# A change to a kernel

A Trainium2 kernel in raw Bass. Each change is traced through the code before it is run; then its result is given, and at the end why.

## The inputs

From the reference program:

~~~python
D_MODEL = 1024
BATCH = 1
SEQ = 1024
DEPTH = 1
MEM_LEN = 256
ROPE_THETA = 10000.0
MAX_POS_OFFSET = 1024
RET_HEADS = 4
RET_DK = 64
RET_DV = 64
RET_CHUNK = 128
RET_W = RET_HEADS * RET_DV
SGU_GROUPS = 4
SGU_DIM = 64
SGU_CHUNK = 128
SGU_W = SGU_GROUPS * SGU_DIM
MLA_HEADS = 8
MLA_Q_RANK = 256
MLA_KV_RANK = 128
MLA_NOPE = 64
MLA_ROPE = 32
MLA_V = 64
MLA_W = MLA_HEADS * MLA_V
ATTN_BLOCK = 128
D_MIX = RET_W + SGU_W + MLA_W
IN_COLS = 4 * RET_W + 2 * SGU_W + MLA_Q_RANK + MLA_KV_RANK + MLA_ROPE
XA_HEADS = 4
XA_DIM = 128
XA_W = XA_HEADS * XA_DIM
N_EXPERTS = 16
N_GROUPS = 4
EXPERTS_PER_GROUP = N_EXPERTS // N_GROUPS
TOP_K = 2
D_EXPERT = 256
DEEPNORM_ALPHA = (2 * DEPTH) ** 0.25
DEEPNORM_BETA = (8 * DEPTH) ** -0.25
LN_EPS = 1e-5
kernel_name = 'hybrid_retention_sgu_mla_moe'
~~~

The reference program's inputs, by name, type and shape:

~~~text
x: float32 [1, 1024, 1024]
mem: float32 [1, 256, 1024]
positions: int32 [1, 1024]
w_in: float32 [1, 1024, 1952]
w_out: float32 [1, 1024, 1024]
sgu_ln_g: float32 [1, 256]
sgu_ln_b: float32 [1, 256]
sgu_w: float32 [1, 4, 128, 128]
sgu_b: float32 [1, 4, 128]
mla_q_norm_g: float32 [1, 256]
mla_w_uq: float32 [1, 256, 768]
mla_kv_norm_g: float32 [1, 128]
mla_w_ukv: float32 [1, 128, 1024]
xa_wq: float32 [1, 1024, 512]
xa_wk: float32 [1, 1024, 512]
xa_wv: float32 [1, 1024, 512]
xa_wo: float32 [1, 512, 1024]
ln_mix_g: float32 [1, 1024]
ln_mix_b: float32 [1, 1024]
ln_xa_g: float32 [1, 1024]
ln_xa_b: float32 [1, 1024]
ln_moe_g: float32 [1, 1024]
ln_moe_b: float32 [1, 1024]
router_w: float32 [1024, 16]
router_bias: float32 [16]
expert_w_gate: float32 [1, 16, 1024, 256]
expert_w_up: float32 [1, 16, 1024, 256]
expert_w_down: float32 [1, 16, 256, 1024]
~~~

## The kernel

This version passes the check below. Parts that the changes do not touch are left out, as marked.

~~~python
import math
import concourse.bass as bass
import numpy as np
from concourse import mybir
f32 = mybir.dt.float32
f32r = mybir.dt.float32r
i32 = mybir.dt.int32
bf16 = mybir.dt.bfloat16
ACT = mybir.ActivationFunctionType
ALU = mybir.AluOpType
AX = mybir.AxisListType
P = 128
S, D = 1024, 1024
NT = S // P
KD = D // P
MEM = 256
RH, RD = 4, 64
RW = RH * RD
SG, SD = 4, 64
SW = SG * SD
MH, NOPE, ROPE, MV = 8, 64, 32, 64
MQ = NOPE + ROPE
QR, KVR = 256, 128
MW = MH * MV
XH, XD = 4, 128
XW = XH * XD
# ... lines 27 to 35 left out
MLA_SCALE = MQ ** -0.5
# ... lines 37 to 42 left out
C_ID, C_MASK, C_DEC, C_QDEC, C_INNER, C_ST, C_FREQ, C_TRI = 0, 128, 256, 768, 1024, 1280, 1282, 1346
# ... lines 44 to 46 left out
KEYS_EARLY = 2
# ... lines 48 to 72 left out
def over(ap, shape):
    return ap.broadcast_to(shape)
def project(nc, k):
# ... lines 76 to 101 left out
    EARLY, LATE = slice(0, HALF), slice(HALF, S)
    w_loaded = [k.sem(f"w_loaded{i}") for i in range(RAWW)]
    small_loaded = k.sem("small_loaded")
# ... lines 105 to 114 left out
    var_ready = k.sem("var_ready")
    rstd_ready = k.sem("rstd_ready")
# ... lines 117 to 124 stand in the diff
        def slice_free(eng, c, s):
            if c and s < KD - 1:
# ... lines 127 to 137 left out
        def _(sp):
            for c in range(4):
                for s in range(KD):
# ... lines 141 to 152 left out
                    if n == 2:
                        sp.dma_start(k.cst[:], A["cst"]).then_inc(small_loaded, 16)
                        sp.dma_start(posi[:], A["positions"]).then_inc(small_loaded, 16)
                if c == 0:
                    sp.dma_start(gsg[:], over(A["sgu_ln_g"], [P, SW])).then_inc(norm_loaded, 16)
                    sp.dma_start(bsg[:], over(A["sgu_ln_b"], [P, SW])).then_inc(norm_loaded, 16)
# ... lines 159 to 162 left out
            sp.dma_start(k.sgb[:], A["sgu_bT"]).then_inc(k.up_loaded, 16)
            sp.dma_start(k.wuq[:], A["w_uq"].rearrange("(k p) n -> p k n", p=P)).then_inc(k.up_loaded, 16)
            sp.dma_start(k.wukv[:], A["w_ukv"]).then_inc(k.up_loaded, 16)
            sp.dma_start(k.wsg[:], A["sgu_wT"]).then_inc(k.up_loaded, 16)
        @block.scalar
        def _(act):
            def split_w(c, s):
# ... lines 170 to 173 left out
                act.activation(whi[:, s, 0:w], wraw[:, s, 0:w], ACT.Copy).then_inc(w_hi_done, 1)
            def split_late(s):
                act.wait_ge(x_late_loaded[s % RAWX], 16 * (s // RAWX + 1))
                act.activation(xhi[:, s, LATE], xraw[:, s % RAWX, LATE], ACT.Copy).then_inc(x_late_hi_done, 1)
            for s in range(KD):
                act.wait_ge(x_loaded[s % RAWX], 16 * (s // RAWX + 1))
                act.activation(xhi[:, s, EARLY], xraw[:, s % RAWX, EARLY], ACT.Copy).then_inc(x_hi_done, 1)
# ... lines 181 to 190 left out
            for u, (c, t) in enumerate(units):
# ... lines 192 to 194 left out
                if c == CH_VG:
                    act.activation(k.rv[:, t, :], ps[:, b, 0:RW], ACT.Copy).then_inc(act_part, 1)
                    if t >= 2:
                        act.wait_ge(unit_taken, u - 1)
                    act.activation(xraw[:, t % 2, 0:RW], ps[:, b, RW:2 * RW], ACT.Tanh, scale=0.5).then_inc(act_part, 1)
                elif c == CH_UV:
                    act.activation(k.su[:, t, :], ps[:, b, 0:SW], ACT.Copy).then_inc(act_part, 1)
                elif c == CH_LAT:
                    if t:
                        act.wait_ge(act_part, 2 * t)
                    act.activation(junk[:, 0:QR], ps[:, b, 0:QR], ACT.Square, accum_out=ssq[:, t, 0:1]).then_inc(act_part, 1)
                    act.wait_ge(act_part, 2 * t + 1)
                    act.activation(junk[:, 0:KVR], ps[:, b, QR:QR + KVR], ACT.Square, accum_out=ssq[:, t, 1:2]).then_inc(act_part, 1)
        @block.tensor
        def _(pe):
            def part(u, s):
                c, t = units[u]
# ... lines 212 to 228 left out
            pe.wait_ge(x_late_lo_done, KD)
            for u in range(BANKS, len(units)):
# ... lines 231 to 236 stand in the diff
            def link(ins):
                chain[0] += 1
# ... lines 239 to 246 left out
            def reduce_angles(s):
# ... lines 248 to 251 left out
                if s == 2:
                    dve.wait_ge(small_loaded, 32)
                    link(dve.tensor_copy(posf[:], posi[:]))
                    freq = k.cst[:, None, C_FREQ:C_FREQ + NF]
                    link(dve.tensor_tensor(ang[:], over(posf[:, :, None], [P, NT, NF]), over(freq, [P, NT, NF]), ALU.mult))
# ... lines 257 to 267 left out
            def prepare_weights():
# ... lines 269 to 271 left out
                last.then_inc(k.up_ready, 1)
                dve.tensor_scalar(k.wukv[:], k.wukv[:], k.gkv[:, 0:1], None, ALU.mult).then_inc(k.up_ready, 1)
                dve.tensor_tensor(k.wsg[:], k.wsg[:], over(k.cst[:, None, C_TRI:C_TRI + P], [P, SG, P]), ALU.mult)\
                   .then_inc(k.up_ready, 1)
# ... lines 276 to 291 left out
            for u, (c, t) in enumerate(units):
# ... lines 293 to 333 left out
                else:
                    dve.wait_ge(act_part, 3 * NT + 2 * t + 2)
                    dve.scalar_tensor_tensor(k.sg[:, t, :], xraw[:, t % 2, 0:RW], 1.0, ps[:, b, RW:2 * RW], ALU.add, ALU.mult)\
                       .then_inc(unit_taken, 1)
        @block.gpsimd
        def _(pool):
# ... lines 340 to 345 left out
            for t in range(NT):
                pool.wait_ge(act_part, 2 * t + 2)
                link(pool.tensor_scalar(ssq[:, t, 0:1], ssq[:, t, 0:1], 1.0 / QR, EPS, ALU.mult, ALU.add))
                link(pool.tensor_scalar(ssq[:, t, 1:2], ssq[:, t, 1:2], 1.0 / KVR, EPS, ALU.mult, ALU.add))
# ... lines 350 to 352 left out
            for t in range(NT):
                pool.wait_ge(var_ready, t + 1)
# ... lines 355 to 360 stand in the diff
    qkt = at("qk_T", 188, [P, 2, 4 * P])
    wuq, wukv, wsg, sgb = k.wuq, k.wukv, k.wsg, k.sgb
    sc = at("ret_scores", 204, [P, RH, P])
    qdt = at("ret_qd", 206, [P, 2 * P])
    mv4 = at("ret_mv", 10.25, [P, RH, 2])
    st4 = at("ret_stat", 10.375, [P, RH, 6])
    rs4 = at("ret_rstd", 10.5, [P, RH])
    half4 = at("ret_half", 10.5625, [P, RH])
    ve4 = at("ret_var", 10.625, [P, RH])
    state = at("ret_state", 10.75, [P, 2, 2 * RD])
    qtok = at("q_tok", 89, [P, 2, MH, MQ])
    ta = at("mla_rope_a", 95, [P, MH, ROPE])
    tb = at("mla_rope_b", 96, [P, MH, ROPE])
    kd = at("ret_kd", 97, [P, 2, RH, RD])
    on = at("ret_on", 99, [P, RH, RD])
# ... lines 376 to 383 stand in the diff
    kv_sum = k.sem("kv_sum")
    out_sum = k.sem("out_sum")
    kn_sum = k.sem("kn_sum")
    q_t = k.sem("q_t")
    lat_copied = k.sem("lat_copied")
    qk_copied = k.sem("qk_copied")
# ... lines 390 to 393 left out
    kr_copied = k.sem("kr_copied")
# ... lines 395 to 398 left out
    rstd_ready = k.ret_rstd_ready = k.sem("rstd_ready2")
    out_taken = k.sem("out_taken")
    state_made = k.sem("state_made")
# ... lines 402 to 410 stand in the diff
            sp.dma_start(k.mem_early[:], A["memT"].rearrange("(s p) n -> p s n", p=P)).then_inc(k.early_loaded, 16)
            wk = A["xa_wk"].rearrange("(s p) n -> p s n", p=P)
            for h in range(KEYS_EARLY):
                sp.dma_start(k.wk_early[h][:], wk[:, :, h * XD:(h + 1) * XD]).then_inc(k.early_loaded, 16)
# ... lines 415 to 434 stand in the diff
                    pe.wait_ge(state_zeroed, 1)
                    pe.wait_ge(k.up_ready, 3)
                pe.wait_ge(lat_copied, t + 1)
                if t:
                    pe.wait_ge(v_copied, t)
                pe.matmul(ps[:, 2, :], lat[:, b, QR:QR + KVR], wukv[:, MW:2 * MW], start=True, stop=True).then_inc(v_sum, 1)
                pe.wait_ge(qk_copied, t + 1)
                if t:
                    pe.wait_ge(kn_copied, 2 * t)
                    pe.wait_ge(state_made, t)
# ... lines 445 to 499 stand in the diff
                act.wait_ge(v_sum, t + 1)
# ... lines 501 to 519 stand in the diff
            chain = [0]
            def link(ins):
                chain[0] += 1
                ins.then_inc(dve_chain, 1)
                dve.wait_ge(dve_chain, chain[0])
            dve.memset(state[:], 0.0).then_inc(state_zeroed, 1)
            for t in range(NT):
# ... lines 527 to 533 stand in the diff
                    dve.wait_ge(out_sum, t)
                dve.tensor_tensor(qdt[:], qkt[:, b, 0:2 * P], cst[:, C_QDEC:C_QDEC + 2 * P], ALU.mult).then_inc(qd_made, 1)
# ... lines 536 to 546 stand in the diff
                    last = dve.tensor_tensor(tb[:, 4 * j:4 * j + 4, :], x[:, j], sb_, ALU.mult)
                link(last)
                if t >= 2:
                    dve.wait_ge(q_t, t - 1)
                dve.tensor_tensor(qtok[:, b, :, NOPE:NOPE + 16], ta[:, :, 0:16], tb[:, :, 16:32], ALU.subtract)
# ... lines 552 to 576 stand in the diff
                    link(dve.scalar_tensor_tensor(k.mixA[:, t, 0:RW], on[:].rearrange("p h d -> p (h d)"), 0.5, k.sg[:, t, :],
# ... lines 578 to 584 stand in the diff
            chain = [0]
            def link(ins):
# ... lines 587 to 590 left out
            for t in range(NT):
                if t >= 2:
                    pool.wait_ge(kv_sum, t - 1)
                if t + 1 < NT:
                    pool.tensor_tensor(kd[:, t % 2].rearrange("p h d -> p (h d)"), k.qk[:, t, RW:2 * RW],
                                       cst[:, C_INNER:C_INNER + RW], ALU.mult).then_inc(kd_made, 1)
                pool.wait_ge(var_ready, t + 1)
                link(pool.tensor_scalar(ve4[:, :, None], mv4[:, :, 1:2], EPS, None, ALU.add))
                if t:
                    pool.wait_ge(out_taken, t)
                pool.tensor_tensor(rs4[:], ve4[:], half4[:], ALU.pow).then_inc(rstd_ready, 1)
def mix_out(nc, k, sps, others, rinv, done):
    at, A, cst = k.at, k.dram, k.cst
# ... lines 604 to 614 left out
    ident = cst[:, C_ID:C_ID + P]
# ... lines 616 to 618 left out
    keys_sum, keys_taken = k.sem("keys_sum"), k.sem("keys_taken")
# ... lines 620 to 628 left out
    scored, pv_done, (probs_copied, probs_all), o_taken, gated = (done[n] for n in ("scored", "values", "probs_copied", "taken", "gated"))
    tps = sps
    acc = others
    k.mix_last = acc[NT % 2][:].rearrange("p j c -> p (j c)"), g, b, summed, taken
    class Mix:
        @staticmethod
        def sync(sp):
# ... lines 636 to 638 left out
            sp.dma_start(g[:], over(A["ln_mix_g"], [P, D])).then_inc(loaded, 16)
            sp.dma_start(b[:], over(A["ln_mix_b"], [P, D])).then_inc(loaded, 16)
# ... lines 641 to 643 left out
            sp.wait_ge(keys_sum, XH - KEYS_EARLY)
# ... lines 645 to 651 left out
        def turn(pe, t):
            if t == 0:
                pe.wait_ge(gated, 1)
                pe.wait_ge(keys_taken, 1)
# ... lines 656 to 665 left out
        def first_key(pe):
            pe.wait_ge(k.mem_loaded, 16 * (1 + XH - KEYS_EARLY))
            for s in range(KD):
                last = pe.matmul(sps[:, 0, 0, 0:MEM], k.wk_late[0][:, s, :], k.memT[:, s, :], start=(s == 0), stop=(s == KD - 1))
            last.then_inc(keys_sum, 1)
        @staticmethod
        def tensor(pe):
# ... lines 673 to 677 left out
            last.then_inc(keys_sum, 1)
            for t in range(NT):
                if 2 <= t + 1 < NT:
                    Mix.turn(pe, t + 1)
                if t == 1:
                    pe.wait_ge(keys_taken, XH - KEYS_EARLY)
# ... lines 684 to 699 left out
        def split_high(act, s):
            if s == 0:
                act.wait_ge(*scored)
                act.wait_ge(k.w_out_loaded, 16 * KD)
            act.activation(whi[:, s, :], wraw[:, s, :], ACT.Copy).then_inc(w_hi, 1)
# ... lines 705 to 718 left out
        def key_out(dve, u):
            dve.wait_ge(keys_sum, u + 1)
            src = acc[0][:, 0, 0:MEM] if u else sps[:, 0, 0, 0:MEM]
            dve.tensor_copy(k.xkT[:, KEYS_EARLY + u, :], src).then_inc(keys_taken, 1)
# ... lines 723 to 727 left out
        def scale(dve, t):
            dve.wait_ge(mix_t, t + 1)
            dve.tensor_tensor(tps[:, t % 2, 1, :], k.mixB[:, t, :], tps[:, t % 2, 1, :], ALU.mult).then_inc(m_normed, 1)
# ... lines 731 to 768 left out
        def gpsimd(pool):
# ... lines 770 to 774 left out
            def widen(t):
# ... lines 776 to 778 left out
                pool.tensor_copy(wide[t % 2][:].rearrange("p (h d) -> p h d", d=MV), over(rinv[:, t, :, None], [P, MH, MV])).then_inc(wide_made, 1)
# ... lines 780 to 790 left out
def attend(nc, k):
    at, A, cst = k.at, k.dram, k.cst
# ... lines 793 to 795 left out
    rsum = at("row_sum", 28.0625, [P, NT, MH])
    rinv = at("row_inv", 28.5, [P, NT, MH])
    zeros = at("zeros", 185, [P, ROW])
    k_hi = at("k_hi", 30, [P, MH, S], f32r)
    q_hi = at("q_hi", 189.25, [P, 2, MH, P], f32r)
    k_lo = at("k_lo", 105, [P, MH, S], f32r)
    q_lo = at("q_lo", 137, [P, NT, MH, P], f32r)
    SPLIT = 3
    ident = cst[:, C_ID:C_ID + P]
    units = [(i, h) for i in range(NT) for h in range(0, MH, 2 if i < 4 else 1)]
    older = len(k.used)
# ... lines 807 to 811 left out
    pT_copied_act = k.sem("pT_copied_act")
    pv_done = k.sem("pv_done")
# ... lines 814 to 824 stand in the diff
            nc.Block() as block:
        mix = mix_out(nc, k, sps, (tps, ops), rinv, dict(scored=(scored, len(units)), values=(pv_done, len(units)), probs_copied=((pT_copied, pT_copied_act), len(units)),
                                                   taken=o_taken, gated=ret_gated))
        @block.sync
        def _(sp):
# ... lines 830 to 833 left out
            sp.wait_ge(keys_taken, KEYS_EARLY)
# ... lines 835 to 837 left out
            for h in range(KEYS_EARLY, XH):
                sp.dma_start(k.wk_late[h - KEYS_EARLY][:], wk[:, :, h * XD:(h + 1) * XD]).then_inc(k.mem_loaded, 16)
            for s in range(KD):
                sp.wait_ge(scored, units.index((s + 1, 0)) if s + 1 < NT else len(units))
                sp.dma_start(k.w_out_raw[:, s, :], A["w_out"][s * P:(s + 1) * P, :]).then_inc(k.w_out_loaded, 16)
            mix.sync(sp)
# ... lines 844 to 847 left out
        def _(pe):
            def scores(u):
# ... lines 850 to 852 left out
                if i == SPLIT:
                    pe.wait_ge(k_old_lo_made, units[u][1] // 2 + 1)
                if i >= SPLIT and units[u][1] == 0:
                    pe.wait_ge(q_lo_made, i - SPLIT + 1)
                    pe.wait_ge(k_lo_made, i - SPLIT + 1)
# ... lines 858 to 866 left out
            def turn(u):
                pe.wait_ge(exps, 2 * (u + 1))
                if u == 0:
                    pe.wait_ge(keys_taken, KEYS_EARLY)
                for j, (h, a, z) in enumerate(parts(u)):
                    if u:
                        pe.wait_ge(pT_copied if j == 0 else pT_copied_act, u)
                    for m in range(z - a):
                        last = pe.transpose(tps[:, j, m * P:(m + 1) * P], prob[:, u % 2, j, m * P:(m + 1) * P], ident)
                    last.then_inc(p_t, 1)
            def values(u):
                i, h0 = units[u]
# ... lines 879 to 883 left out
                if u == units.index((1, 0)):
                    pe.wait_ge(ret_normed, 1)
                for m in range(i + 1):
                    for h in (h0, h0 + 1):
                        r = slice(MV * (h % 2), MV * (h % 2) + MV)
                        src = probT[:, u % 2, h - h0, m * P:(m + 1) * P] if n == 1 else probT[:, (u + h - h0) % 2, m // 4, (m % 4) * P:(m % 4 + 1) * P]
                        last = pe.matmul(ops[r, i % 2, (h // 2) * P:(h // 2 + 1) * P], k.v[:, m, h * MV:(h + 1) * MV], src,
# ... lines 891 to 905 stand in the diff
                scores(u)
                if 3 <= u < one + 3:
# ... lines 908 to 912 left out
            mix.first_key(pe)
# ... lines 914 to 916 left out
            mix.turn(pe, 0)
            values(n - 2)
            mix.tensor(pe)
# ... lines 920 to 926 stand in the diff
                act.activation(k_hi[0:MQ, :, tok], k.kT[0:MQ, :, tok], ACT.Copy).then_inc(k_hi_made, 1)
            def queries_high(t):
# ... lines 929 to 935 stand in the diff
                    _, a, z = parts(v)[1]
                    act.wait_ge(p_t, 2 * (v + 1))
                    if v >= 2:
                        act.wait_ge(pv_done, v - 1)
                    act.activation(probT[:, v % 2, 1, 0:(z - a) * P], tps[:, 1, 0:(z - a) * P], ACT.Copy).then_inc(pT_copied_act, 1)
                if u < len(units):
                    i, h = units[u]
# ... lines 943 to 947 left out
                    else:
                        act.activation(prob[:, u % 2].rearrange("p j n -> p (j n)")[:, 0:(i + 1) * P],
                                       sps[:, u % 2].rearrange("p j n -> p (j n)")[:, 0:(i + 1) * P], ACT.Exp,
# ... lines 951 to 963 stand in the diff
                        keys_high(units[u][0] + 1)
                    if units[u][1] == 4:
                        queries_high(units[u][0] + 1)
            mix.scalar(act)
        @block.vector
        def _(dve):
# ... lines 970 to 974 left out
            def take(i):
                dve.wait_ge(pv_done, units.index((i + 1, 0)) if i + 1 < NT else len(units))
                link(dve.reciprocal(rinv[:, i, :], rsum[:, i, :]))
                dve.tensor_copy(k.mixB[:, i, :], ops[:, i % 2, :]).then_inc(o_taken, 1)
# ... lines 979 to 985 stand in the diff
                dve.scalar_tensor_tensor(k.mixA[:, NT - 1, 0:RW], on[:].rearrange("p h d -> p (h d)"), 0.5, k.sg[:, NT - 1, :],
                                         ALU.mult, ALU.mult).then_inc(ret_gated, 1)
            for u in range(len(units) + 2):
                if u == 2:
                    end_retention()
                if u < len(units):
                    i, h = units[u]
# ... lines 993 to 995 left out
                    link(dve.tensor_tensor(d, d, over(cst[:, None, C_MASK:C_MASK + P], [P, d.shape[1], P]), ALU.add))
# ... lines 997 to 1002 left out
                if u == len(units):
                    mix.key_out(dve, 0)
                if u >= 2:
# ... lines 1006 to 1010 left out
                    dve.tensor_copy(probT[:, v % 2, 0, 0:(z - a) * P], tps[:, 0, 0:(z - a) * P]).then_inc(pT_copied, 1)
                    if units[v][0] and v == units.index((units[v][0], 0)) + 1:
                        take(units[v][0] - 1)
            mix.scale(dve, 0)
            for s in range(2):
                mix.split_low(dve, s)
            mix.rest(dve, 0)
            take(NT - 1)
            mix.vector(dve)
# ... lines 1020 to 1026 stand in the diff
            def queries_low(t):
                pool.wait_ge(q_hi_made, t - SPLIT + 1)
# ... lines 1029 to 1044 stand in the diff
            mix.gpsimd(pool)
def cross_attend(nc, k):
    at, A, cst = k.at, k.dram, k.cst
# ... lines 1048 to 1055 left out
    qtok = at("xq_tok", 85, [P, XW])
    qT = at("xqT", 87, [P, XH, P])
    prob = at("xprob", 20, [P, XH, MEM])
# ... lines 1059 to 1103 left out
    ident = cst[:, C_ID:C_ID + P]
# ... lines 1105 to 1117 left out
    with nc.psum_tensor("x_tps", [P, 2, 512], f32) as tps, nc.psum_tensor("x_qps", [P, 512], f32) as qps, \
            nc.psum_tensor("x_sps", [P, 2, 512], f32) as sps, nc.psum_tensor("x_ops", [P, 512], f32) as ops, \
            nc.psum_tensor("x_acc", [P, 2, 512], f32) as acc, nc.Block(no_gpsimd_drain=True) as block:
# ... lines 1121 to 1123 left out
        def _(sp):
# ... lines 1125 to 1128 left out
            sp.dma_start(rb[:], over(A["router_bias"], [P, NE])).then_inc(loaded, 16)
            sp.wait_ge(v_sum, 2)
            sp.dma_start(g[:], over(A["ln_xa_g"], [P, D])).then_inc(loaded, 16)
            sp.dma_start(b[:], over(A["ln_xa_b"], [P, D])).then_inc(loaded, 16)
            sp.wait_ge(w_lo, XH)
            sp.dma_start(k.e_dn[:], A["w_dn"][0].rearrange("s p n -> p s n")).then_inc(k.dn_loaded, 16)
            sp.dma_start(k.g3[:], over(A["ln_moe_g"], [P, D])).then_inc(k.gains_loaded, 16)
            sp.dma_start(k.b3[:], over(A["ln_moe_b"], [P, D])).then_inc(k.gains_loaded, 16)
# ... lines 1137 to 1315 left out
        def _(act):
            def x_high(t):
# ... lines 1318 to 1320 left out
                act.activation(xhi[:].rearrange(flat), tps[:].rearrange(flat), ACT.Copy).then_inc(x_hi, 1)
            def copy_x2(t):
# ... lines 1323 to 1325 left out
                act.activation(x2T[:].rearrange("p s c -> p (s c)"), tps[:].rearrange(flat), ACT.Copy).then_inc(x2_copied, 1)
            def negated(t):
                act.wait_ge(logit, t + 1)
                act.activation(neg_exp[:, t, :], qps[:, 0:NE], ACT.Exp, scale=-1.0).then_inc(neg_done, 1)
            x_high(0)
            act.wait_ge(k.wq_loaded, 16)
            for s in range(KD):
                act.activation(k.wq_hi[:, s, :], k.wq_raw[:, s, :], ACT.Copy).then_inc(q_hi, 1)
            for t in range(NT + 1):
                if t:
# ... lines 1336 to 1338 left out
                    act.activation(probT[:].rearrange(flat), tps[:].rearrange(flat), ACT.Copy).then_inc(pT_taken, 1)
                if t < NT:
                    act.wait_ge(q_sum, t + 1)
                    act.activation(qtok[:], qps[:], ACT.Copy, scale=XA_SCALE).then_inc(q_taken, 1)
                if t:
# ... lines 1344 to 1346 left out
                    act.activation(ohi[:].rearrange(flat), ops[:], ACT.Copy).then_inc(o_hi, 1)
                if t < NT:
                    act.wait_ge(q_t, t + 1)
                    act.activation(qT[:].rearrange(flat), qps[:], ACT.Copy).then_inc(qT_taken, 1)
# ... lines 1351 to 1363 left out
                if t == 0:
                    for s in range(XH):
                        act.wait_ge(o_loaded, 16 * XH)
                        act.activation(k.xwo_hi[:, s, :], rawo[:, s, :], ACT.Copy).then_inc(w_hi, 1)
# ... lines 1368 to 1562 left out
def experts(nc, k):
    at, A, cst = k.at, k.dram, k.cst
# ... lines 1565 to 1591 left out
    ident = cst[:, C_ID:C_ID + P]
# ... lines 1593 to 1622 left out
    with nc.psum_tensor("rowsT_ps", [P, 3, 512], f32) as tps, nc.psum_tensor("h_ps", [P, 2, 512], f32) as hps, \
            nc.psum_tensor("y_ps", [P, 3, 512], f32) as yps, nc.Block(no_gpsimd_drain=True) as block:
# ... lines 1625 to 1896 left out
def overflow(nc, k):
    at, A, cst = k.at, k.dram, k.cst
# ... lines 1899 to 1906 left out
    ident = cst[:, C_ID:C_ID + P]
# ... lines 1908 to 1925 left out
    with nc.psum_tensor("ovT_ps", [P, 2, 512], f32) as tps, nc.psum_tensor("ov_h_ps", [P, 512], f32) as hps, \
            nc.psum_tensor("ov_y_ps", [P, 2, 512], f32) as yps, nc.Block(no_gpsimd_drain=True) as block:
# ... lines 1928 to 2030 left out
def program(nc, A, upto=99):
# ... lines 2032 to 2034 left out
    k.sem = nc.alloc_semaphore
    k.cst = at("constants", 0, [P, C_COLS])
    k.sin = at("sin", 6, [P, NT, NF])
    k.cos = at("cos", 8, [P, NT, NF])
    k.qk = at("qk", 12, [P, NT, 2 * RW])
    k.rv = at("rv", 28, [P, NT, RW])
    k.sg = at("sg", 36, [P, NT, RW])
    k.su = at("su", 44, [P, NT, SW])
    k.sv = at("sv", 52, [P, NT, SW])
    k.cq = at("cq", 60, [P, NT, QR])
    k.ckv = at("ckv", 68, [P, NT, KVR])
    k.kr = at("kr", 72, [P, NT, ROPE])
    k.mixA = at("mix_ret_sgu", 73, [P, NT, RW + SW])
    k.mixB = at("mix_mla", 89, [P, NT, MW])
    k.kT = at("mla_kT", 105, [P, MH, S])
    k.qT = at("mla_qT", 137, [P, NT, MH, P])
# ... lines 2051 to 2053 left out
    k.wukv = at("w_ukv", 198, [P, 2 * MW])
    k.wsg = at("sgu_wT", 202, [P, SG, P])
    k.gq, k.gkv, k.sgb = at("q_norm_g", 10, [P, 2]), at("kv_norm_g", 10.0625, [P, 1]), at("sgu_bias", 10.125, [P, SG])
    k.up_loaded, k.up_ready = k.sem("up_loaded"), k.sem("up_ready")
# ... lines 2058 to 2065 left out
    k.xkT, k.xv = at("xkT", 6, [P, XH, MEM]), at("xv", 16, [P, 2, XW])
    k.mem_early = at("mem_early", 60, [P, KD, MEM])
    k.wk_early = [at(f"xa_wk_early{h}", (68, 52)[h], [P, KD, XD]) for h in range(KEYS_EARLY)]
    k.early_loaded = k.sem("early_loaded")
# ... lines 2070 to 2083 left out
    used = []
    for i, f in enumerate(phases[:upto]):
        def sem(name):
            used.append(nc.alloc_semaphore(name))
            return used[-1]
        k.sem, k.used = sem, used
# ... lines 2090 to 2130 left out
~~~

## The check

Each version is built for the chip and then run in the instruction-level simulator with its race detector on. The run must end, and the outputs must be finite and agree with the reference within bounds. A version can fail by a data race, a semaphore race, a deadlock, NaN or inf, wrong values, a read of memory that it has not written, or a refusal by the build. The simulator fills memory that was never written with NaN and refuses most reads of bytes that still belong to an earlier tile.

## Change 1, to the kernel above

~~~diff
--- before.py
+++ after.py
@@ -117,8 +117,11 @@
     pool_chain = k.sem("pool_chain")
     angles = k.sem("angles")
     tables = k.sem("tables")
-    with nc.psum_tensor("unit_ps", [P, 4, 512], f32) as ps, \
+    ident = k.cst[:, C_ID:C_ID + P]
+    k.lat_t, k.qk_t = k.sem("lat_t"), k.sem("qk_t")
+    with nc.psum_tensor("unit_ps", [P, 4, 512], f32) as ps, nc.psum_tensor("ahead_ps", [P, 4, 512], f32) as ahead, \
             nc.Block() as block:
+        k.ahead = ahead
         units = [(c, t) for c in (CH_QK, CH_LAT, CH_UV, CH_VG) for t in range(NT)]
         order = [CH_QK, CH_LAT, CH_UV, CH_VG]
         BANKS = 4
@@ -231,6 +234,11 @@
                 pe.wait_ge(unit_taken, u - BANKS + 1)
                 for s in range(KD):
                     part(u, s)
+            pe.wait_ge(small_loaded, 32)
+            turn_latents(pe, k, ahead[:, 0, :], 0, ident)
+            turn_ret(pe, k, ahead[:, 1, :], 0, ident)
+            pe.wait_ge(k.up_ready, 3)
+            gate_tiles(pe, k, ahead[:, 3, :], 0)
         @block.vector
         def _(dve):
             chain = [0]
@@ -355,6 +363,21 @@
                 link(pool.tensor_scalar(mv[:, 1:2], mv[:, 1:2], EPS, None, ALU.add))
                 pool.wait_ge(unit_taken, 2 * NT + t)
                 pool.tensor_tensor(rs[:, 0:1], mv[:, 1:2], halfs[:, 0:1], ALU.pow).then_inc(rstd_ready, 1)
+def turn_latents(pe, k, bank, t, ident):
+    for j in range(QR // P):
+        pe.transpose(bank[:, j * P:(j + 1) * P], k.cq[:, t, j * P:(j + 1) * P], ident)
+    pe.transpose(bank[:, QR:QR + KVR], k.ckv[:, t, :], ident)
+    pe.transpose(bank[0:ROPE, 3 * P:4 * P], k.kr[:, t, :], ident).then_inc(k.lat_t, 1)
+def turn_ret(pe, k, bank, t, ident):
+    for j in range(4):
+        last = pe.transpose(bank[:, j * P:(j + 1) * P], k.qk[:, t, j * P:(j + 1) * P], ident)
+    last.then_inc(k.qk_t, 1)
+def gated(t):
+    return (t % 2 * SG // 2 + x for x in range(SG // 2))
+def gate_tiles(pe, k, bank, t):
+    two = slice(t - t % 2, t - t % 2 + 2)
+    for x, g in enumerate(gated(t)):
+        pe.matmul(bank[:, RW + x * 2 * SD:RW + (x + 1) * 2 * SD], k.wsg[:, g, :], k.sv[:, two, g * SD:(g + 1) * SD], start=True, stop=True)
 def prepare(nc, k):
     at, A, cst = k.at, k.dram, k.cst
     lat = at("lat_T", 185, [P, 2, QR + KVR])
@@ -376,8 +399,9 @@
     ident = cst[:, C_ID:C_ID + P]
     HD = 4 * MQ
     state_zeroed = k.sem("state_zeroed")
-    lat_t = k.sem("lat_t")
-    qk_t = k.sem("qk_t")
+    lat_t, qk_t = k.lat_t, k.qk_t
+    k.early_sum = k.sem("early_keys_sum")
+    Q = 0
     v_sum = k.sem("v_sum")
     q_sum = k.sem("q_sum")
     sc_sum = k.sem("sc_sum")
@@ -402,9 +426,11 @@
     kd_made = k.sem("kd_made")
     dve_chain = k.sem("chain2")
     pool_chain = k.sem("pool_chain2")
-    with nc.psum_tensor("banks2", [P, 8, 512], f32) as ps, \
+    with nc.psum_tensor("banks2", [P, 4, 512], f32) as ps, \
             nc.Block() as block:
-        k.ret_last = on, mv4, rs4, ps
+        lat_ps, qk_ps, kv_ps, out_ps = (k.ahead[:, j, :] for j in range(4))
+        sc_ps = ps[:, 3, :], kv_ps
+        k.ret_last = on, mv4, rs4, out_ps
         @block.sync
         def _(sp):
             sp.wait_ge(lat_t, NT)
@@ -415,20 +441,11 @@
         @block.tensor
         def _(pe):
             def latents_T(t):
-                if t:
-                    pe.wait_ge(kr_copied, t)
-                pe.transpose(ps[:, 0, 0:P], k.cq[:, t, 0:P], ident)
-                pe.transpose(ps[:, 0, P:2 * P], k.cq[:, t, P:2 * P], ident)
-                pe.transpose(ps[:, 0, 2 * P:3 * P], k.ckv[:, t, :], ident)
-                pe.transpose(ps[0:ROPE, 0, 3 * P:4 * P], k.kr[:, t, :], ident).then_inc(lat_t, 1)
+                pe.wait_ge(kr_copied, t)
+                turn_latents(pe, k, lat_ps, t, ident)
             def ret_T(t):
-                if t:
-                    pe.wait_ge(qk_copied, t)
-                for j in range(4):
-                    last = pe.transpose(ps[:, 1, j * P:(j + 1) * P], k.qk[:, t, j * P:(j + 1) * P], ident)
-                last.then_inc(qk_t, 1)
-            latents_T(0)
-            ret_T(0)
+                pe.wait_ge(qk_copied, t)
+                turn_ret(pe, k, qk_ps, t, ident)
             for t in range(NT):
                 b = t % 2
                 if t == 0:
@@ -445,55 +462,59 @@
                 for h in (0, 2, 1, 3):
                     r = slice(RD * (h % 2), RD * (h % 2) + RD)
                     q, kk = (qkt[r, b, (j + h // 2) * P:(j + h // 2 + 1) * P] for j in (0, 2))
-                    o = ps[:, 5 + h % 2, (h % 2) * 2 * P + (h // 2) * P:(h % 2) * 2 * P + (h // 2 + 1) * P]
+                    o = sc_ps[h % 2][:, (h % 2) * 2 * P + (h // 2) * P:(h % 2) * 2 * P + (h // 2 + 1) * P]
                     last = pe.matmul(o, kk, q, start=True, stop=True)
                 last.then_inc(sc_sum, 1)
                 if t:
                     pe.wait_ge(out_taken, t)
-                for g in range(SG):
-                    pe.matmul(ps[:, 7, RW + g * SD:RW + (g + 1) * SD], wsg[:, g, :],
-                              k.sv[:, t, g * SD:(g + 1) * SD], start=True, stop=True)
+                    gate_tiles(pe, k, out_ps, t)
                 if t:
                     pe.wait_ge(qT_copied, 2 * t)
                 for j in range(2):
                     for s in range(QR // P):
-                        last = pe.matmul(ps[:, 3 + j, 0:HD], lat[:, b, s * P:(s + 1) * P],
+                        last = pe.matmul(ps[:, Q + j, 0:HD], lat[:, b, s * P:(s + 1) * P],
                                          wuq[:, s, j * HD:(j + 1) * HD], start=(s == 0), stop=(s == QR // P - 1))
                 last.then_inc(q_sum, 1)
                 pe.wait_ge(sc_decayed, t + 1)
                 pe.wait_ge(qd_made, t + 1)
                 for j in range(2):
-                    pe.matmul(ps[:, 7, j * P:(j + 1) * P], qdt[:, j * P:(j + 1) * P], state[:, j, :], start=True, stop=False)
+                    pe.matmul(out_ps[:, j * P:(j + 1) * P], qdt[:, j * P:(j + 1) * P], state[:, j, :], start=True, stop=False)
                     for h in (2 * j, 2 * j + 1):
-                        last = pe.matmul(ps[:, 7, h * RD:(h + 1) * RD], sc[:, h, :], k.rv[:, t, h * RD:(h + 1) * RD],
+                        last = pe.matmul(out_ps[:, h * RD:(h + 1) * RD], sc[:, h, :], k.rv[:, t, h * RD:(h + 1) * RD],
                                          start=False, stop=(h == 2 * j + 1))
                 last.then_inc(out_sum, 1)
                 if t + 1 < NT:
                     pe.wait_ge(kd_made, t + 1)
                     for j in range(2):
-                        last = pe.matmul(ps[:, 6, j * P:(j + 1) * P],
+                        last = pe.matmul(kv_ps[:, j * P:(j + 1) * P],
                                          kd[:, b, 2 * j:2 * j + 2, :].rearrange("p h d -> p (h d)"),
                                          k.rv[:, t, j * P:(j + 1) * P], start=True, stop=True)
                     last.then_inc(kv_sum, 1)
                     latents_T(t + 1)
                     ret_T(t + 1)
                 for j in range(4):
-                    last = pe.matmul(ps[:, 5, j * P:(j + 1) * P], wukv[:, j * P:(j + 1) * P],
+                    last = pe.matmul(sc_ps[0][:, j * P:(j + 1) * P], wukv[:, j * P:(j + 1) * P],
                                      lat[:, b, QR:QR + KVR], start=True, stop=True)
                 last.then_inc(kn_sum, 1)
                 pe.wait_ge(q_rotated, t + 1)
                 for h in range(MH):
-                    last = pe.transpose(ps[0:MQ, 3 + h // 4, (h % 4) * P:(h % 4 + 1) * P], qtok[:, b, h, :], ident)
+                    last = pe.transpose(ps[0:MQ, Q + h // 4, (h % 4) * P:(h % 4 + 1) * P], qtok[:, b, h, :], ident)
                 last.then_inc(q_t, 1)
+            pe.wait_ge(k.early_loaded, 16 * (1 + KEYS_EARLY))
+            pe.wait_ge(lat_copied, NT)
+            pe.wait_ge(kr_copied, NT)
+            for s in range(KD):
+                last = pe.matmul(lat_ps[:, 0:MEM], k.wk_early[0][:, s, :], k.mem_early[:, s, :], start=(s == 0), stop=(s == KD - 1))
+            last.then_inc(k.early_sum, 1)
         @block.scalar
         def _(act):
             def copy_latents(t):
                 act.wait_ge(lat_t, t + 1)
-                act.activation(lat[:, t % 2, :], ps[:, 0, 0:QR + KVR], ACT.Copy).then_inc(lat_copied, 1)
+                act.activation(lat[:, t % 2, :], lat_ps[:, 0:QR + KVR], ACT.Copy).then_inc(lat_copied, 1)
                 act.wait_ge(qk_t, t + 1)
                 if t >= 2:
                     act.wait_ge(qd_made, t - 1)
-                act.activation(qkt[:, t % 2, :], ps[:, 1, :], ACT.Copy).then_inc(qk_copied, 1)
+                act.activation(qkt[:, t % 2, :], qk_ps, ACT.Copy).then_inc(qk_copied, 1)
             copy_latents(0)
             for t in range(NT):
                 tok = slice(t * P, (t + 1) * P)
@@ -501,19 +522,19 @@
                 act.activation(k.v[:, t, :], ps[:, 2, :], ACT.Copy).then_inc(v_copied, 1)
                 act.wait_ge(q_sum, t + 1)
                 act.activation(qtok[:, t % 2, :, 0:NOPE].rearrange("p (j h) d -> p j h d", j=2),
-                               ps[:, 3:5, 0:HD].rearrange("p j (h d) -> p j h d", d=MQ)[:, :, :, 0:NOPE], ACT.Copy)\
+                               ps[:, Q:Q + 2, 0:HD].rearrange("p j (h d) -> p j h d", d=MQ)[:, :, :, 0:NOPE], ACT.Copy)\
                    .then_inc(qn_copied, 1)
                 if t + 1 < NT:
                     copy_latents(t + 1)
                 act.wait_ge(kn_sum, t + 1)
                 for j in range(2):
                     act.activation(k.kT[0:NOPE, j:MH:2, tok],
-                                   ps[NOPE * j:NOPE * (j + 1), 5, :].rearrange("p (h t) -> p h t", t=P), ACT.Copy)\
+                                   sc_ps[0][NOPE * j:NOPE * (j + 1), :].rearrange("p (h t) -> p h t", t=P), ACT.Copy)\
                        .then_inc(kn_copied, 1)
                 act.wait_ge(q_t, t + 1)
                 for j in range(2 if t + 1 < NT else 1):
                     act.activation(k.qT[0:MQ, t, 4 * j:4 * j + 4, :],
-                                   ps[0:MQ, 3 + j, :].rearrange("p (h t) -> p h t", t=P), ACT.Copy, scale=MLA_SCALE)\
+                                   ps[0:MQ, Q + j, :].rearrange("p (h t) -> p h t", t=P), ACT.Copy, scale=MLA_SCALE)\
                        .then_inc(qT_copied, 1)
         @block.vector
         def _(dve):
@@ -527,7 +548,7 @@
                 b = t % 2
                 tok = slice(t * P, (t + 1) * P)
                 dve.wait_ge(lat_copied, t + 1)
-                dve.tensor_copy(k.kT[NOPE:MQ, :, tok], over(ps[0:ROPE, 0:1, 3 * P:4 * P], [ROPE, MH, P]))\
+                dve.tensor_copy(k.kT[NOPE:MQ, :, tok], over(lat_ps[0:ROPE, None, 3 * P:4 * P], [ROPE, MH, P]))\
                    .then_inc(kr_copied, 1)
                 dve.wait_ge(qk_copied, t + 1)
                 if t:
@@ -536,11 +557,11 @@
                 dve.wait_ge(sc_sum, t + 1)
                 decay = cst[:, C_DEC:C_DEC + RH * P].rearrange("p (h n) -> p h n", n=P)
                 for j in range(2):
-                    last = dve.tensor_tensor(sc[:, j:RH:2, :], ps[:, 5 + j, 2 * P * j:2 * P * (j + 1)].rearrange("p (h n) -> p h n", n=P),
+                    last = dve.tensor_tensor(sc[:, j:RH:2, :], sc_ps[j][:, 2 * P * j:2 * P * (j + 1)].rearrange("p (h n) -> p h n", n=P),
                                              decay[:, j:RH:2, :], ALU.mult)
                 last.then_inc(sc_decayed, 1)
                 dve.wait_ge(qn_copied, t + 1)
-                x = ps[:, 3:5, 0:HD].rearrange("p j (h d) -> p j h d", d=MQ)[:, :, :, NOPE:MQ]
+                x = ps[:, Q:Q + 2, 0:HD].rearrange("p j (h d) -> p j h d", d=MQ)[:, :, :, NOPE:MQ]
                 for j in range(2):
                     cb, sb_ = (over(z[:, t:t + 1, 32:64], [P, 4, ROPE]) for z in (k.cos, k.sin))
                     dve.tensor_tensor(ta[:, 4 * j:4 * j + 4, :], x[:, j], cb, ALU.mult)
@@ -552,25 +573,27 @@
                 dve.tensor_tensor(qtok[:, b, :, NOPE + 16:MQ], tb[:, :, 0:16], ta[:, :, 16:32], ALU.add).then_inc(q_rotated, 1)
                 dve.wait_ge(out_sum, t + 1)
                 for h in range(RH):
-                    last = dve.bn_stats(st4[:, h, :], ps[:, 7, h * RD:(h + 1) * RD])
+                    last = dve.bn_stats(st4[:, h, :], out_ps[:, h * RD:(h + 1) * RD])
                 link(last)
                 for h in range(RH):
                     last = dve.bn_aggr(mv4[:, h, :], st4[:, h, :])
                 last.then_inc(var_ready, 1)
-                for g in range(SG):
-                    dve.scalar_tensor_tensor(k.mixA[:, t, RW + g * SD:RW + (g + 1) * SD], ps[:, 7, RW + g * SD:RW + (g + 1) * SD],
-                                             sgb[:, g:g + 1], k.su[:, t, g * SD:(g + 1) * SD], ALU.add, ALU.mult)
+                two = slice(t - b, t - b + 2)
+                for x, g in enumerate(gated(t)):
+                    dve.scalar_tensor_tensor(k.mixA[:, two, RW + g * SD:RW + (g + 1) * SD],
+                                             out_ps[:, RW + x * 2 * SD:RW + (x + 1) * 2 * SD].rearrange("p (t d) -> p t d", t=2),
+                                             sgb[:, g:g + 1], k.su[:, two, g * SD:(g + 1) * SD], ALU.add, ALU.mult)
                 if t + 1 < NT:
                     dve.wait_ge(kv_sum, t + 1)
                     for h in range(RH):
                         r = slice(RD * (h % 2), RD * (h % 2) + RD)
-                        blk = ps[r, 6, (h // 2) * P + RD * (h % 2):(h // 2) * P + RD * (h % 2) + RD]
+                        blk = kv_ps[r, (h // 2) * P + RD * (h % 2):(h // 2) * P + RD * (h % 2) + RD]
                         st = state[r, h // 2, r]
                         last = dve.scalar_tensor_tensor(st, st, cst[r, C_ST + h // 2:C_ST + h // 2 + 1], blk, ALU.mult, ALU.add)
                     last.then_inc(state_made, 1)
                     dve.wait_ge(rstd_ready, t + 1)
                     for h in range(RH):
-                        last = dve.tensor_scalar(on[:, h, :], ps[:, 7, h * RD:(h + 1) * RD], mv4[:, h, 0:1], rs4[:, h:h + 1],
+                        last = dve.tensor_scalar(on[:, h, :], out_ps[:, h * RD:(h + 1) * RD], mv4[:, h, 0:1], rs4[:, h:h + 1],
                                                  ALU.subtract, ALU.mult)
                     last.then_inc(out_taken, 1)
                     dve.wait_ge(out_taken, t + 1)
@@ -578,7 +601,7 @@
                                                   ALU.mult, ALU.mult))
                 else:
                     dve.wait_ge(q_t, NT)
-                    dve.tensor_scalar(k.qT[0:MQ, t, 4:8, :], ps[0:MQ, 4, :].rearrange("p (h t) -> p h t", t=P), MLA_SCALE, None, ALU.mult)\
+                    dve.tensor_scalar(k.qT[0:MQ, t, 4:8, :], ps[0:MQ, Q + 1, :].rearrange("p (h t) -> p h t", t=P), MLA_SCALE, None, ALU.mult)\
                        .then_inc(qT_copied, 1)
         @block.gpsimd
         def _(pool):
@@ -814,11 +837,11 @@
     o_taken = k.sem("o_taken")
     dve_chain, zeroed = k.sem("chain3"), k.sem("zeroed")
     ret_normed, ret_gated = k.sem("ret_normed"), k.sem("ret_gated")
-    keys_sum, keys_taken = k.sem("early_keys_sum"), k.sem("early_keys_taken")
+    keys_sum, keys_taken = k.early_sum, k.sem("early_keys_taken")
     k_hi_made, q_hi_made, q_lo_made, k_lo_made, k_old_lo_made = (
         k.sem(n) for n in ("k_hi_made", "q_hi_made", "q_lo_made", "k_lo_made", "k_old_lo_made"))
     on, mv4, rs4, ret_ps = k.ret_last
-    nc.clear_and_free_semaphores([s for s in k.used[:older] if s is not k.ret_rstd_ready and s is not k.early_loaded])
+    nc.clear_and_free_semaphores([s for s in k.used[:older] if s not in (k.ret_rstd_ready, k.early_loaded, k.early_sum)])
     with nc.psum_tensor("s_ps", [P, 2, 2, 512], f32) as sps, \
             nc.psum_tensor("t_ps", [P, 2, 512], f32) as tps, \
             nc.psum_tensor("o_ps", [P, 2, 512], f32) as ops, \
@@ -891,15 +914,12 @@
                                          start=(m == 0), stop=(m == i))
                 last.then_inc(pv_done, n)
             def early_keys(h):
-                if h == 0:
-                    pe.wait_ge(k.early_loaded, 16 * (1 + KEYS_EARLY))
                 for s in range(KD):
                     last = pe.matmul(tps[:, h, 0:MEM], k.wk_early[h][:, s, :], k.mem_early[:, s, :], start=(s == 0), stop=(s == KD - 1))
                 last.then_inc(keys_sum, 1)
             n = len(units)
             one = units.index((4, 0))
             scores(0)
-            early_keys(0)
             scores(1)
             early_keys(1)
             for u in range(2, n):
@@ -920,7 +940,7 @@
         @block.scalar
         def _(act):
             def keys_high(t):
-                if t == 0:
+                if t == SPLIT:
                     act.wait_ge(ret_gated, 1)
                     act.wait_ge(keys_taken, KEYS_EARLY)
                 tok = slice(t * P, (t + 1) * P)
@@ -929,7 +949,7 @@
                 if t - 2 >= SPLIT:
                     act.wait_ge(scored, units.index((t - 1, 0)))
                 act.activation(q_hi[0:MQ, t % 2], k.qT[0:MQ, t], ACT.Copy).then_inc(q_hi_made, 1)
-            early = {3: 0, 4: 1, 5: 2, 7: SPLIT}
+            early = {3: SPLIT, 5: 0, 6: 1, 7: 2}
             for u in range(len(units) + 2):
                 if u >= 2:
                     v = u - 2
@@ -951,13 +971,15 @@
                                        bias=nmx[:, u % 2, 0:1], accum_out=rsum[:, i, h:h + 1]).then_inc(exps, 2)
                 if u < KEYS_EARLY:
                     act.wait_ge(keys_sum, u + 1)
-                    act.activation(k.xkT[:, u, :], tps[:, u, 0:MEM], ACT.Copy).then_inc(keys_taken, 1)
-                if u == len(units):
-                    for s in range(3):
+                    act.activation(k.xkT[:, u, :], (tps if u else k.ahead)[:, u, 0:MEM], ACT.Copy).then_inc(keys_taken, 1)
+                if u == len(units) - 1:
+                    for s in range(2):
                         mix.split_high(act, s)
+                if u == len(units) + 1:
+                    mix.split_high(act, 2)
                 if u in early:
                     keys_high(early[u])
-                if u == 8:
+                if u == 4:
                     queries_high(SPLIT)
                 if u < len(units) and SPLIT <= units[u][0] < NT - 1:
                     if units[u][1] == 2:
@@ -979,7 +1001,7 @@
             def end_retention():
                 dve.wait_ge(k.ret_rstd_ready, NT)
                 for h in range(RH):
-                    last = dve.tensor_scalar(on[:, h, :], ret_ps[:, 7, h * RD:(h + 1) * RD], mv4[:, h, 0:1], rs4[:, h:h + 1],
+                    last = dve.tensor_scalar(on[:, h, :], ret_ps[:, h * RD:(h + 1) * RD], mv4[:, h, 0:1], rs4[:, h:h + 1],
                                              ALU.subtract, ALU.mult)
                 last.then_inc(ret_normed, 1)
                 dve.wait_ge(ret_normed, 1)
@@ -1020,7 +1042,7 @@
         @block.gpsimd
         def _(pool):
             def keys_low(t):
-                pool.wait_ge(k_hi_made, t + 1)
+                pool.wait_ge(k_hi_made, t + 1 if t > SPLIT else 1)
                 tok = slice(t * P, (t + 1) * P)
                 pool.tensor_tensor(k_lo[0:MQ, :, tok], k.kT[0:MQ, :, tok], k_hi[0:MQ, :, tok].bitcast(f32), ALU.subtract)\
                     .then_inc(k_lo_made, 1)
@@ -1029,16 +1051,14 @@
                 pool.tensor_tensor(q_lo[0:MQ, t], k.qT[0:MQ, t], q_hi[0:MQ, t % 2].bitcast(f32), ALU.subtract)\
                     .then_inc(q_lo_made, 1)
             pool.memset(zeros[:], 0.0).then_inc(zeroed, 1)
-            pool.wait_ge(k_hi_made, SPLIT)
+            keys_low(SPLIT)
+            queries_low(SPLIT)
+            pool.wait_ge(k_hi_made, SPLIT + 1)
             for h in range(0, MH, 2):
                 pool.wait_ge(scored, units.index((SPLIT - 1, h)) + 1)
                 heads, tok = slice(h, h + 2), slice(0, SPLIT * P)
                 pool.tensor_tensor(k_lo[0:MQ, heads, tok], k.kT[0:MQ, heads, tok], k_hi[0:MQ, heads, tok].bitcast(f32), ALU.subtract)\
                     .then_inc(k_old_lo_made, 1)
-                if h == 0:
-                    keys_low(SPLIT)
-                if h == 2:
-                    queries_low(SPLIT)
             for t in range(SPLIT + 1, NT):
                 keys_low(t)
                 queries_low(t)
~~~

### Trace

1. Hunks, in order.
 - `project`: adds `ahead_ps` (4 banks), makes `lat_t` and `qk_t` early, and keeps `k.ahead`.
 - PE tail of `project`: tile 0 transposes into ahead 0 and 1, and gate matmuls into ahead 3.
 - Helpers `turn_latents`, `turn_ret`, `gated`, `gate_tiles` are new.
 - `prepare`: `banks2` shrinks to 4 banks; `lat_ps, qk_ps, kv_ps, out_ps` are ahead 0 to 3; `sc_ps` is bank 3 and `kv_ps`; `Q = 0`.
 - Early key 0 moves to the PE tail of `prepare` on `k.early_sum`.
 - DVE gate works on two tiles per instruction.
 - `attend`: `k.early_sum` is kept from the clear; `early_keys(0)` and its load wait go.
 - Act: order of `keys_high`, `queries_high(SPLIT)` at u=4, `split_high` moved.
 - Pool: `keys_low(SPLIT)` and `queries_low(SPLIT)` move before the old keys.

2. PSUM layout. `unit_ps` takes banks 0-3 and `ahead_ps` 4-7, eight in all, the whole 16 KiB of a partition. Both close with the `with`; `banks2` then needs four. Could it land on ahead? With lowest-first allocation it takes the four that `unit_ps` had, 0-3. In `attend`, `s_ps` holds 4 banks (0-3), `t_ps` 4-5, `o_ps` 6-7. So ahead 0 is `tps[:, 0]` and ahead 3 is `ops[:, 1]`, the bank 7 that `ret_ps` had before.

3. Who makes tile 0's operands in `project`? The last PE unit is u=31, which waits `unit_taken` >= 28. Units 0-7 are QK, 8-15 LAT, 16-23 UV. So QK, LAT and UV banks are taken. `gate_tiles(.., 0)` reads `sv` tiles 0 and 1. Pool's `pool.wait_ge(unit_taken, 2 * NT + t)` guards the reuse of `rs` after the previous unit's take; the DVE's own lines, which write `sv`, are left out. The constants come under `small_loaded` 32 (16+16), and `wsg` under `up_ready` 3: the three printed increments of `prepare_weights`, which need loads and not these PE instructions.

4. Semaphore lifetime. `lat_t` is 1 and `qk_t` is 1 when `prepare` begins. Would a clear between phases lose that? `used = []` stands outside the loop and `attend` clears `k.used[:older]`, which fits lists that survive until `attend`; the loop's remaining lines are left out. In `prepare`, transposes for t=1..7 bring both to 8, so `sp.wait_ge(lat_t, NT)` and act's `lat_t, t + 1` are met.

5. `prepare` loop. Removed `if t:` guards lose nothing, since the helpers are called only with t+1 from 1 to 7; `latents_T(1)` waits `kr_copied` 1, and DVE makes that copy after `lat_copied` 1. Banks: v in 2, q in 0-1, scores in 3 and 6, kn in 3, kv in 6, out and gate in 7. Each keeps its former sharing: kn waits behind `sc_decayed` on PE, the next scores behind `kn_copied` 2t and `state_made` t.

6. Accumulation in bank 7. Gate matmuls with `start=True` write columns 256-511. Then j=0 opens columns 0-127 and adds heads 0 and 1, before j=1 opens 128-255. The Trainium skill's PSUM page states that `first_mm` clears the bits of a whole bank but not its data, so the gate's finished sums survive and no open group is cut. At t=0 the gate data come from `project`; nothing else writes bank 7 between.

7. Gate indices. t=0: g 0,1 over tiles 0-1; t=1: g 2,3 over tiles 0-1; t=6 and 7 cover tiles 6-7. Every (tile, group) of `mixA` columns 256-511 is written once. Offsets `RW + x*128` end at 512. PE output has 128 columns against a moving operand of 2x64, equal counts; DVE's output, PSUM view and `su` are all [P,2,64] with one PSUM tensor. The gate for t waits `out_taken` t, incremented after DVE's gate reads of t-1.

8. Is `sv` overwritten early? `wk_early[1]` at 52 takes 4 KiB, 52-56, tiles 0-3 of `sv`. Its DMA waits `lat_t` 8, issued in trip t=6, and the skill's TensorE page says matmuls complete in program order, so gates through t=6 are done. The t=7 gate reads tiles 6-7 at 58-60. `mem_early` 60-68 takes `cq`, and `wk_early[0]` 68-72 takes `ckv`, both last read by the tile 7 transposes. Closed.

9. Early key 0. PE waits `early_loaded` 48 = 16 x 3, `lat_copied` 8 and `kr_copied` 8, then writes bank 4 columns 0-255 and raises `early_sum` to 1. The DMAs depend on `lat_t` only, so no cycle forms. In `attend` it is excluded from the clear; act at u=0 waits 1 and reads `k.ahead[:, 0, 0:256]`; `early_keys(1)` writes `tps[:, 1]` and makes 2. Could a transpose overwrite bank 4 first? `turn(0)` has `pe.wait_ge(keys_taken, KEYS_EARLY)`, and act's second increment follows that read. Closed.

10. Retention's last tile reads bank 7 through `ret_ps`. PE's first write to `ops[:, 1]` is at unit (1,0), after `ret_normed`. Closed.

11. Act's order: u=3 tile 3, u=5 tile 0, u=6 tile 1, u=7 tile 2. `k_hi` at 30-62 covers `sg`, `wk_early[1]` and part of `mem_early`, so the first call must wait; `if t == SPLIT` is now that first call. `ret_gated` comes from DVE's u=2. Counts: tile 3 makes `k_hi_made` 1, tiles 0-2 make 4, tile 4 makes 5. Pool waits 1 for tile 3, 4 for the old keys, 5 for tile 4. All match.

12. In-place lows: `k_lo` shares 105 with `kT`, `q_lo` shares 137 with `qT`. `keys_low(SPLIT)` now runs while units i<3 are still scored. Does one of those read token tile 3 or query tile 3? Causal widths are (i+1)*P, at most 384, as the exp line shows; the score operands themselves are left out. Act's reads of tile 3 precede `k_hi_made` 1 and `q_hi_made` 1. PE at unit 12 waits `k_old_lo_made`, `q_lo_made` 1, `k_lo_made` 1.

13. `split_high(0)` at the last unit waits `scored` for all units and eight loads; these loads wait `scored` only. PE has issued the last scores by then, so act blocks finitely. The place of `whi` is left out; its wait covers the score operands.

14. Weighing: no printed line breaks an order, and counts agree. The riskiest new access is act's read of `k.ahead` over the bank of `tps[:, 0]`, closed by `keys_taken` in `turn`. Residual risk lies in the left-out phase loop and score operands. The forecast is that the version passes.

Verdict before the run: it passes the check (chance of passing: 78 in 100).

### Result

The version passed the check. It also gave the right result on a Trainium2 chip.

## Why change 1 passed

A near version read memory that it had not written, or went out of bounds:

~~~text
RuntimeError: Attempt to read data for psum tensor banks2 (id: 3) accessed memory that's potentially conflicting with
  - ahead_ps (line 122, 
~~~

From that version to this one (the hunks that bear on the fault; 11 others are left out):

~~~diff
--- before.py
+++ after.py
@@ -122,4 +122,5 @@
     with nc.psum_tensor("unit_ps", [P, 4, 512], f32) as ps, nc.psum_tensor("ahead_ps", [P, 4, 512], f32) as ahead, \
             nc.Block() as block:
+        k.ahead = ahead
         units = [(c, t) for c in (CH_QK, CH_LAT, CH_UV, CH_VG) for t in range(NT)]
         order = [CH_QK, CH_LAT, CH_UV, CH_VG]
@@ -401,5 +402,5 @@
     lat_t, qk_t = k.lat_t, k.qk_t
     k.early_sum = k.sem("early_keys_sum")
-    Q, SC, LAT, QK = 0, (3, 6), 4, 5
+    Q = 0
     v_sum = k.sem("v_sum")
     q_sum = k.sem("q_sum")
@@ -426,7 +427,9 @@
     dve_chain = k.sem("chain2")
     pool_chain = k.sem("pool_chain2")
-    with nc.psum_tensor("banks2", [P, 8, 512], f32) as ps, \
+    with nc.psum_tensor("banks2", [P, 4, 512], f32) as ps, \
             nc.Block() as block:
-        k.ret_last = on, mv4, rs4, ps
+        lat_ps, qk_ps, kv_ps, out_ps = (k.ahead[:, j, :] for j in range(4))
+        sc_ps = ps[:, 3, :], kv_ps
+        k.ret_last = on, mv4, rs4, out_ps
         @block.sync
         def _(sp):
@@ -440,8 +443,8 @@
             def latents_T(t):
                 pe.wait_ge(kr_copied, t)
-                turn_latents(pe, k, ps[:, LAT, :], t, ident)
+                turn_latents(pe, k, lat_ps, t, ident)
             def ret_T(t):
                 pe.wait_ge(qk_copied, t)
-                turn_ret(pe, k, ps[:, QK, :], t, ident)
+                turn_ret(pe, k, qk_ps, t, ident)
             for t in range(NT):
                 b = t % 2
@@ -491,5 +494,5 @@
                     ret_T(t + 1)
                 for j in range(4):
-                    last = pe.matmul(ps[:, SC[0], j * P:(j + 1) * P], wukv[:, j * P:(j + 1) * P],
+                    last = pe.matmul(sc_ps[0][:, j * P:(j + 1) * P], wukv[:, j * P:(j + 1) * P],
                                      lat[:, b, QR:QR + KVR], start=True, stop=True)
                 last.then_inc(kn_sum, 1)
@@ -508,9 +511,9 @@
             def copy_latents(t):
                 act.wait_ge(lat_t, t + 1)
-                act.activation(lat[:, t % 2, :], ps[:, LAT, 0:QR + KVR], ACT.Copy).then_inc(lat_copied, 1)
+                act.activation(lat[:, t % 2, :], lat_ps[:, 0:QR + KVR], ACT.Copy).then_inc(lat_copied, 1)
                 act.wait_ge(qk_t, t + 1)
                 if t >= 2:
                     act.wait_ge(qd_made, t - 1)
-                act.activation(qkt[:, t % 2, :], ps[:, QK, :], ACT.Copy).then_inc(qk_copied, 1)
+                act.activation(qkt[:, t % 2, :], qk_ps, ACT.Copy).then_inc(qk_copied, 1)
             copy_latents(0)
             for t in range(NT):
@@ -546,5 +549,5 @@
                 tok = slice(t * P, (t + 1) * P)
                 dve.wait_ge(lat_copied, t + 1)
-                dve.tensor_copy(k.kT[NOPE:MQ, :, tok], over(ps[0:ROPE, LAT:LAT + 1, 3 * P:4 * P], [ROPE, MH, P]))\
+                dve.tensor_copy(k.kT[NOPE:MQ, :, tok], over(lat_ps[0:ROPE, None, 3 * P:4 * P], [ROPE, MH, P]))\
                    .then_inc(kr_copied, 1)
                 dve.wait_ge(qk_copied, t + 1)
@@ -591,5 +594,5 @@
                     dve.wait_ge(rstd_ready, t + 1)
                     for h in range(RH):
-                        last = dve.tensor_scalar(on[:, h, :], ps[:, 7, h * RD:(h + 1) * RD], mv4[:, h, 0:1], rs4[:, h:h + 1],
+                        last = dve.tensor_scalar(on[:, h, :], out_ps[:, h * RD:(h + 1) * RD], mv4[:, h, 0:1], rs4[:, h:h + 1],
                                                  ALU.subtract, ALU.mult)
                     last.then_inc(out_taken, 1)
~~~

The easiest place to break is the hand-over of banks from `project` to `prepare`. PE now writes tile 0's transposes and gate products into `ahead_ps` before `prepare` opens its own PSUM tensor. What keeps it right is `k.ahead = ahead` together with `lat_ps, qk_ps, kv_ps, out_ps = (k.ahead[:, j, :] for j in range(4))`: every later read goes through the tensor that was written, and `banks2` shrinks to `[P, 4, 512]`.

The near version had `banks2` as `[P, 8, 512]` and read the same banks as `ps[:, LAT, :]`, `ps[:, QK, :]` and `ps[:, 7, :]`, with `LAT, QK = 4, 5`. The message says a read of `banks2` touched memory "potentially conflicting with" `ahead_ps`. The rule, from the check's text and the message, is that most reads of bytes that still belong to an earlier tile are refused under another tile's name. The message does not name the reading instruction; likely it is act's first copy, `ps[:, LAT, 0:QR + KVR]`.

The same rule explains `(tps if u else k.ahead)[:, u, 0:MEM]`, since early key 0 is written through `lat_ps` in `prepare` but read in `attend`, and `ret_ps`, which is now `out_ps`. On a chip the near version's addresses would probably have held the same data; not run.

The trace in hindsight. Step 2 recorded that ahead 0 is `tps[:, 0]` and ahead 3 is `ops[:, 1]`, and steps 9 and 10 followed the reads of both in `attend`. No step stated the rule that reads must go through the writing tensor; step 1 only listed the new names. Step 13's "these loads wait `scored` only" is too narrow: `sp.wait_ge(keys_taken, KEYS_EARLY)` stands before them in the same queue, met by act's u=1, and so do waits on `zeroed` and `k.rows_zeroed`, met by Pool's first memset and by sync's own stores, so the step's conclusion holds. Steps 3 and 4 rested on left-out lines for the normalising of `sv` and the phase loop's semaphore handling, and steps 12 and 13 for the score operands and `whi`. Step 2 assumed lowest-first allocation; the near version's conflict does not test that, since an eight-bank `banks2` fills PSUM and overlaps `ahead_ps` in any case. The pass settles these doubts for the simulator, and the reported chip run gave the right result.

To carry over. When a phase's first PSUM writes move into the phase before, check that every later read names the tensor that was written, not a new tensor over the same banks, since the simulator refuses the latter.
